# A change to a kernel

A Trainium2 kernel in raw Bass for eight cores. Each change is traced through the code before it is run; then its result is given, and at the end why.

## The inputs

From the reference program:

~~~python
D_MODEL = 1024
BATCH = 2
SEQ = 8192
DEPTH = 1
HEAD_DIM = 128
ATT_HEADS = 4
DILATED_PAIRS = ((128, 1), (512, 4), (2048, 16))
N_DIL_GROUPS = len(DILATED_PAIRS)
Q_W = N_DIL_GROUPS * ATT_HEADS * HEAD_DIM
KV_W = ATT_HEADS * HEAD_DIM
POOL_WINDOWS = (2, 4, 8, 16)
N_POOL_GROUPS = len(POOL_WINDOWS)
POOL_GROUP_DIM = 128
POOL_W = N_POOL_GROUPS * POOL_GROUP_DIM
MIX_W = KV_W + POOL_W
IN_W = Q_W + 2 * KV_W + POOL_W
BLOCK = 128
ROT_DIM = HEAD_DIM // 4
ROT_HALF = ROT_DIM // 2
ROPE_THETA = 500000.0
N_MEM = 256
X_HEADS = 4
X_W = X_HEADS * HEAD_DIM
D_FF = ((8 * D_MODEL // 3 + 255) // 256) * 256
EPS = 1e-6
NEG_INF = -1e30
kernel_name = "hybrid_pool_dilated_attn_block"
def setup_inputs(seed: int = 0) -> dict:
    key = jax.random.key(seed)
    ks = jax.random.split(key, 24)
    f32 = jnp.float32
    def w(k, shape, fan_in):
        return jax.random.normal(k, shape, f32) * (fan_in ** -0.5)
    def gain(k, shape):
        return 1.0 + 0.02 * jax.random.normal(k, shape, f32)
    x = jax.random.normal(ks[0], (BATCH, SEQ, D_MODEL), f32)
    mem = jax.random.normal(ks[1], (BATCH, N_MEM, D_MODEL), f32)
    offset = jax.random.randint(ks[2], (BATCH, 1), 0, 4096, dtype=jnp.int32)
    positions = jnp.arange(SEQ, dtype=jnp.int32)[None, :] + offset
    return {
        "x": x,
        "mem": mem,
        "positions": positions,
        "mix_norm_g": gain(ks[3], (DEPTH, D_MODEL)),
        "w_in": w(ks[4], (DEPTH, D_MODEL, IN_W), D_MODEL),
        "q_norm_g": gain(ks[5], (DEPTH, HEAD_DIM)),
        "k_norm_g": gain(ks[6], (DEPTH, HEAD_DIM)),
        "pool_w": w(ks[7], (DEPTH, N_POOL_GROUPS, POOL_GROUP_DIM, POOL_GROUP_DIM), POOL_GROUP_DIM),
        "pool_scale": gain(ks[8], (DEPTH, POOL_W)),
        "w_out": w(ks[9], (DEPTH, MIX_W, D_MODEL), MIX_W),
        "cross_norm_g": gain(ks[10], (DEPTH, D_MODEL)),
        "mem_norm_g": gain(ks[11], (DEPTH, D_MODEL)),
        "w_cq": w(ks[12], (DEPTH, D_MODEL, X_W), D_MODEL),
        "w_ckv": w(ks[13], (DEPTH, D_MODEL, 2 * X_W), D_MODEL),
        "cq_norm_g": gain(ks[14], (DEPTH, HEAD_DIM)),
        "ck_norm_g": gain(ks[15], (DEPTH, HEAD_DIM)),
        "w_co": w(ks[16], (DEPTH, X_W, D_MODEL), X_W),
        "ffn_norm_g": gain(ks[17], (DEPTH, D_MODEL)),
        "w_gate_up": w(ks[18], (DEPTH, D_MODEL, 2 * D_FF), D_MODEL),
        "w_down": w(ks[19], (DEPTH, D_FF, D_MODEL), D_FF),
    }
~~~

## The kernel

This version passes the check below. Parts that the changes do not touch are left out, as marked.

~~~python
import contextlib
import numpy as np
import concourse.bass as bass
import concourse.mybir as mybir
from concourse.bass_utils import run_bass_kernel_spmd
F32 = mybir.dt.float32
BF16 = mybir.dt.bfloat16
I32 = mybir.dt.int32
AF = mybir.ActivationFunctionType
ALU = mybir.AluOpType
N_CORES = 8
TOK = 2048
HALO = 2048
D = 1024
DFF = 2816
PI = float(np.pi)
ARENA_BYTES = 207 * 1024
KB = 1024
C_CROSS, C_MEM, C_FFN, C_CQ, C_CK, C_MIX = 0, 8, 16, 24, 25, 26
C_CQS, C_EPS = 34, 35
C_QG, C_KG = 36, 37
NCOL = 38
SC = float(128.0 ** -0.5)
EPSV = 1e-6
DBG = {}
def numbered(keys):
    return {k: i + 1 for i, k in enumerate(keys)}
UNITS = [(_T, "k") for _T in range(4)] + [(_T, "v") for _T in range(4)]
for _T in range(4, 32):
    if _T < 16:
        UNITS += [(_T, "k"), (_T, "v")]
    else:
        UNITS += [(_T, "v"), (_T, "q0"), (_T, "q1"), (_T, "q2"), (_T, "k")]
        if _T == 16:
            UNITS += [(15, "u"), (16, "u")]
        elif _T < 28:
            UNITS += [(_T, "u")]
        elif _T == 31:
            UNITS += [(t, "u") for t in range(28, 32)]
NU = len(UNITS)
UNIT = numbered(UNITS)
QK = numbered([u for u in UNITS if u[1] not in "uv"])
UU = numbered([u for u in UNITS if u[1] == "u"])
EARLY = UNITS.index((16, "v"))
def unit_bank(s):
    return s % 5 if s < EARLY else (2, 3, 4, 0, 1, 5)[(s - EARLY) % 6]
def bank_before(s):
    return max((r for r in range(s) if unit_bank(r) == unit_bank(s)), default=None)
PAIRS = []
W_SCALED = {8: 4, 9: 5, 10: 6, 11: 7, 12: 8, 13: 9, 14: 10, 15: 11}
for _T in range(32):
    PAIRS += [(_T, ("k",))] if _T < 16 else [(_T, ("q0", "q1")), (_T, ("q2", "k"))]
PAIR = numbered(PAIRS)
PAIR_OF = {(T, ws[-1]): (T, ws) for T, ws in PAIRS}
SLOTS = NU + 5
X_LOADS = [(0, 1), (1, 1), (2, 2)] + [(4 * b, 4) for b in range(1, 5)] + [(T, 2) for T in range(20, 32, 2)]
X_OF = {T0 + t: i for i, (T0, n) in enumerate(X_LOADS) for t in range(n)}
W_ORDER = [0, 1, 3, 4, 5, 2]
W_COL = {"k": 0, "v": 1, "u": 2, "q0": 3, "q1": 4, "q2": 5}
ATT = [(h, r4, g) for h in range(4) for r4 in range(4) for g in (2, 1, 0)]
NA = len(ATT)
LAG = 2
SLOTS_B = 18
def out_units(k):
    return [("o", 2 + k // 4, 2 * (k % 4)), ("o", 2 + k // 4, 2 * (k % 4) + 1)] if k < 8 else []
def cross_units(k):
    n = 2 * (k - 6)
    return [("c", n // 8, n % 8), ("c", n // 8, n % 8 + 1)] if 6 <= k < 16 else [("c", 2, oc) for oc in (4, 5, 6, 7)] if k == 16 else []
SUMS = [("o", tb, oc) for tb in range(2) for oc in range(8)]
# ... lines 70 to 73 left out
SUM = numbered(SUMS)
NORMS = ["mem", ("x", 0), ("x", 1), ("x", 2), ("x", 3), ("f", 0), ("f", 1), ("f", 2), ("f", 3)]
NORM = {n: i for i, n in enumerate(NORMS)}
NORM_SLOT = {("x", 1): 1, ("x", 2): 5, ("x", 3): 8, ("f", 0): 11, ("f", 1): 15}
SLOT_NORM = {k: n for n, k in NORM_SLOT.items()}
def norms_before_slot(k):
    return 2 + sum(1 for v in NORM_SLOT.values() if v < k)
def gu_buffer(j):
    return {0: 0, 1: 2}.get(j, 1 - j % 2)
def gu_loads(j):
    return sum(1 for i in range(j + 1) if gu_buffer(i) == gu_buffer(j))
def x_place(T):
    return 4096 * ((T // 4 + 2) % 3) + 1024 * (T % 4) if T < 16 else 2048 * ((T // 2 - 8) % 3) + 1024 * (T % 2)
def turn_bank(p):
    return 5 + p % 2 if p < 16 else 6
def pool_bank(T):
    return {30: 4, 31: 5}.get(T, 7)
def v_buffer(T):
    return T % 8 if T < 16 else T % 4
def v_stores(i, T=32):
    return 16 * sum(1 for t in range(T) if v_buffer(t) == i)
def turned_lag(T):
    return 6 if T < 31 else 5
def last_reader_of_x(T):
    return max(n for (t, _), n in UNIT.items() if t == T)
def scaled_counts(n):
    return (2 * (n + 1), 2 * (n + 1), 0) if n < 4 else (2 * (n + 1), 8 + n - 3, n - 3)
def build_program():
    nc = bass.Bass("TRN2", target_bir_lowering=False)
    dt = lambda name, shape, dtp, kind="ExternalInput": nc.dram_tensor(name, shape, dtp, kind=kind).ap()
# ... lines 104 to 125 left out
    with es:
        arena = es.enter_context(nc.sbuf_tensor("arena", [128, ARENA_BYTES // 4], F32))
        psall = es.enter_context(nc.psum_tensor("psall", [128, 8 * 512], F32))
        psb = [psall[:, i * 512:(i + 1) * 512] for i in range(8)]
        def sem(name):
            return es.enter_context(nc.semaphore(name))
        def view(off, nelem, dtp):
            sz = 2 if dtp == BF16 else 4
            assert off % 32 == 0, off
            nb = nelem * sz
            assert nb % 4 == 0 and off + nb <= ARENA_BYTES, (off, nb)
            v = arena[:, off // 4:(off + nb) // 4]
            if dtp != F32:
                v = v.bitcast(dtp)
            return v
        def ap2(v, p0, npart, col0, dims):
            pstride = v.ap[0][0]
            return bass.AP(v.tensor, v.offset + p0 * pstride + col0, [[pstride, npart]] + [list(d) for d in dims])
# ... lines 144 to 150 left out
        SS = view(6 * KB, 1024, F32)
# ... lines 152 to 154 left out
        SLAB = [28 * KB + h * 20 * KB for h in range(4)]
        KT = [view(SLAB[h], 4096, BF16) for h in range(4)]
        QT = [[view(SLAB[h] + 8 * KB + g * 4 * KB, 2048, BF16) for g in range(3)] for h in range(4)]
# ... lines 158 to 160 left out
        Z = 181 * KB + 256
# ... lines 162 to 184 left out
        VB = [164 * KB, 124 * KB]
# ... lines 186 to 213 left out
        ACTV = [183 * KB + 256 + 2 * f * KB if f < 8 else (124 + 2 * (f - 8)) * KB for f in range(22)]
# ... lines 215 to 219 left out
        outT_v = outT.rearrange("(k p) t -> p k t", p=128)
        def col(i):
            return cols[:, i:i + 1]
        def xs(T, kc):
            return xb[:, x_place(T) + kc * 128:x_place(T) + kc * 128 + 128]
        S0, RR, EP, SQ, RQ = 0, 32, 64, 96, 160
        def st(base, i, n=1):
            return stat[:, base + i:base + i + n]
        def hv(oc, tb):
            return hT[:, tb * 4096 + oc * 512: tb * 4096 + (oc + 1) * 512]
        l_x = [sem(f"l_x{i}") for i in range(len(X_LOADS))]
# ... lines 231 to 248 left out
        s_s0, s_ep, s_rrl, s_rr = [sem("s_" + n) for n in ("s0", "ep", "rrl", "rr")]
        s_sq, s_red, s_rql, s_rq, s_qs, s_rope, s_ropet = [sem("s_" + n) for n in ("sq", "red", "rql", "rq", "qs", "rope", "ropet")]
        s_vst, s_ust, s_dst, s_pooled = [sem("s_" + n) for n in ("vst", "ust", "dst", "pooled")]
# ... lines 252 to 297 left out
        def den_items(pt, g):
            if g == 2:
                return [(ap2(pt, 0, 128, hf * 128, [[256, 4], [1, 128]]), 0, [[1, 512]]) for hf in range(2)]
            if g == 1:
                return [(pt[:, 512:1024], 0, [[64, 2], [128, 4], [1, 64]]), (pt[:, 0:256], 32, [[128, 4], [1, 64]]),
                        (pt[:, 256:512], 0, [[96, 2], [128, 4], [1, 32]])]
            return [(pt[:, 0:512], 0, [[16, 8], [128, 4], [1, 16]]), (pt[:, 512:960], 8, [[16, 7], [128, 4], [1, 16]]),
                    (pt[:, 960:1024], 0, [[120, 2], [128, 4], [1, 8]])]
        GU = [(half, fg, fl, t2) for half in range(2) for fg in range(11)
              for fl, t2 in ([(0, 0), (1, 0), (0, 1), (1, 1)] if fg == 0 else [(0, 0), (0, 1), (1, 0), (1, 1)])]
        DN = [(half, og, ol, t2) for half in range(2) for og in range(4) for ol in range(2) for t2 in range(2)]
        def pe_program(pe):
            def unit(s):
# ... lines 311 to 316 left out
                if back is not None:
                    T5, what5 = UNITS[back]
                    if what5 == "v":
                        pe.wait_ge(s_vst, T5 + 1)
                    elif what5 == "u":
                        pe.wait_ge(s_ust, UU[(T5, what5)])
                    else:
                        pe.wait_ge(s_qs, QK[(T5, what5)])
                pe.wait_ge(l_x[X_OF[T]], 16)
                n0 = 2 * W_ORDER.index(c)
                new = UNITS.index(next(u for u in UNITS if u[1] == what)) == s
# ... lines 328 to 341 left out
            def gram(T):
                pe.wait_ge(l_x[X_OF[T]], 16)
                if T > 0:
                    pe.wait_ge(s_s0, T)
                for kc in range(8):
                    ins = pe.matmul(psb[7][:, 0:128], lhsT=xs(T, kc), rhs=xs(T, kc), start=kc == 0, stop=kc == 7)
                ins.then_inc(s_gram, 1)
# ... lines 349 to 362 left out
            def conv(T):
                first = T == 16
                if first:
                    pe.wait_ge(l_bm, 16)
                    pe.wait_ge(l_edge, 16)
                pe.wait_ge(s_ust, UU[(T, "u")])
                if first:
                    pe.wait_ge(s_s0, 17)
# ... lines 371 to 386 left out
            def pmm(T):
                if T == 16:
                    pe.wait_ge(s_poolw, 1)
                pe.wait_ge(s_dst, T - 15)
                for g in range(4):
                    ins = pe.matmul(psb[pool_bank(T)][:, g * 128:(g + 1) * 128], lhsT=poolw[:, g * 128:(g + 1) * 128],
                                    rhs=dst[T % 2][:, g * 128:(g + 1) * 128], start=True, stop=True)
                ins.then_inc(s_pmm, 1)
            def slot_rest(s):
                for back in (5, 3, 2):
                    if not 0 <= s - back < NU:
                        continue
                    u = UNITS[s - back]
                    if back == 5 and u in PAIR_OF:
                        turn(PAIR[PAIR_OF[u]] - 1)
                    if back == 3 and u[1] == "u" and u[0] >= 16:
                        pmm(u[0])
                    if back == 2 and u[1] == "u" and u[0] >= 16:
                        conv(u[0])
            seen = -1
            for s in range(NU):
                T = max(t for t, _ in UNITS[:s + 1])
# ... lines 409 to 414 left out
            def S_stage(u):
# ... lines 416 to 419 left out
                if u == 0:
                    pe.wait_ge(s_vst, 32)
                    pe.wait_ge(s_qs, len(QK))
                    pe.wait_ge(s_trA, 16)
                    pe.wait_ge(s_trD, 32)
                if u <= 1:
                    pe.wait_ge(s_ust, UU[(29 + 2 * u, "u")])
                for (pc, n, kst, qmv, _, _) in s_items(h, r4, g):
                    b = b0 + pc // 512
# ... lines 429 to 459 left out
            def sum_bank(u):
                x = SUM[u] - 1
                if x < 2:
                    pe.wait_ge(s_exp, NA)
                else:
                    pe.wait_ge(s_sum, x - 1)
                return psb[x % 2]
            def out_unit(tb, oc):
                bank = sum_bank(("o", tb, oc))
                if oc == 0:
                    pe.wait_ge(s_fin, 13 + tb)
                for kc in range(8):
                    if tb == 0 and oc == 0 and kc % 4 == 0:
                        pe.wait_ge(l_wout[kc // 4], 16)
                    src = attnT[:, kc * TOK + tb * 512: kc * TOK + tb * 512 + 512] if kc < 4 else \
                        pooled[:, (kc - 4) * TOK + tb * 512:(kc - 4) * TOK + tb * 512 + 512]
                    ins = pe.matmul(bank, lhsT=wout[:, kc * 1024 + oc * 128: kc * 1024 + oc * 128 + 128], rhs=src,
                                    start=kc == 0, stop=kc == 7)
                ins.then_inc(s_op, 1)
            def cross_out(tb, oc):
                bank = sum_bank(("c", tb, oc))
                if oc == 0:
                    pe.wait_ge(s_oc, 4 * (tb + 1))
                if tb == 0 and oc == 0:
                    pe.wait_ge(l_wco, 16)
                for kc in range(4):
                    ins = pe.matmul(bank, lhsT=wco[:, kc * 1024 + oc * 128: kc * 1024 + oc * 128 + 128],
                                    rhs=oc_[tb % 2][:, kc * 512:(kc + 1) * 512], start=kc == 0, stop=kc == 3)
                ins.then_inc(s_co, 1)
# ... lines 489 to 502 left out
            def mem_key(hh):
                if hh == 0:
                    pe.wait_ge(s_nrm, 8)
                if hh >= 2:
                    pe.wait_ge(s_kc, hh - 1)
                for kc in range(8):
                    if hh == 0 and kc % 4 == 0:
                        pe.wait_ge(l_wckv[kc // 4], 16)
                    ins = pe.matmul(psb[2 + hh % 2][:, 0:256], lhsT=wckv[:, kc * 1024 + hh * 128: kc * 1024 + hh * 128 + 128],
                                    rhs=memn[:, kc * 256:(kc + 1) * 256], start=kc == 0, stop=kc == 7)
                ins.then_inc(s_mk, 1)
            def mem_key_sums(hh):
                if hh >= 1:
                    pe.wait_ge(s_mkl, hh)
                pe.wait_ge(s_mksq, hh + 1)
                pe.matmul(psb[6][:, 0:256], lhsT=ones, rhs=msq[hh % 2], start=True, stop=True).then_inc(s_mkd, 1)
            def mem_value(mt):
                for kc in range(8):
                    ins = pe.matmul(psb[4 + mt], lhsT=memn[:, kc * 256 + mt * 128: kc * 256 + mt * 128 + 128],
                                    rhs=wckv[:, kc * 1024 + 512: kc * 1024 + 1024], start=kc == 0, stop=kc == 7)
                ins.then_inc(s_mv, 1)
# ... lines 524 to 536 left out
            def query_sums(k):
                if k == 0:
                    pe.wait_ge(s_mkl, 4)
                else:
                    pe.wait_ge(s_cql, k)
                pe.wait_ge(s_cqsq, k + 1)
                pe.matmul(psb[6], lhsT=ones, rhs=sqb[k % 2], start=True, stop=True).then_inc(s_cqd, 1)
            def scores(k, mt):
                hh = k % 4
                if k == 0 and mt == 0:
                    pe.wait_ge(s_vc, 1)
                if mt == 0:
                    pe.wait_ge(s_qc, k + 1)
                if 2 * k + mt > 0:
                    pe.wait_ge(s_cp, 2 * k + mt)
                pe.matmul(psb[4], lhsT=kcT[:, hh * 256 + mt * 128: hh * 256 + mt * 128 + 128], rhs=qc[k % 4],
                          start=True, stop=True).then_inc(s_cs, 1)
# ... lines 554 to 658 left out
        def turned_wait(pe, p):
            T, whats = PAIRS[p]
            if T < 16:
                pe.wait_ge(s_trD, p + 1)
            elif whats[0] == "q0":
                pe.wait_ge(s_trD, T + 1)
            else:
                pe.wait_ge(s_trA, T - 15)
        def act_program(act):
# ... lines 668 to 671 left out
            act.activation(out=ap2(SS, 0, 128, 16, ss3), in_=a3, func=AF.Sin)
            act.activation(out=ap2(SS, 0, 128, 0, ss3), in_=a3, func=AF.Sin, scale=-1.0)
            act.wait_ge(s_ang, 2)
            act.activation(out=cosT, in_=ang2, func=AF.Sin).then_inc(s_trig, 1)
            def scale_w(n, ks):
                c, hf = W_ORDER[n // 2], n % 2
                act.wait_ge(l_cols, 16)
                act.wait_ge(l_wst[n % 4], 16 * (n // 4 + 1))
                for k in ks:
                    kc = hf * 4 + k
                    act.activation(out=wch[c][:, kc * 512:(kc + 1) * 512], in_=wst[n % 4][:, k * 512:(k + 1) * 512],
                                   func=AF.Copy, scale=col(C_MIX + kc)).then_inc(s_wA, 1)
            scale_w(0, (1, 3))
            scale_w(1, (1, 3))
            def load_w(n):
                c, hf = W_ORDER[n // 2], n % 2
                nA, nD, nP = scaled_counts(n - 4)
                act.wait_ge(s_wA, nA)
                act.wait_ge(s_wD, nD)
                if nP:
                    act.wait_ge(s_wP, nP)
                act.dma_start(out=wst[n % 4], in_=w_in_d[c, hf]).then_inc(l_wst[n % 4], 16)
            def row_rms(T):
                i = T % 4
                if T >= 4:
                    act.wait_ge(s_vst, T - 3)
                act.wait_ge(s_init, 3)
                if T < 17:
                    act.wait_ge(s_s0, T + 1)
                else:
                    act.wait_ge(s_ms, T - 16)
                act.activation(out=st(RR, i), in_=st(S0, i), func=AF.Ln, bias=col(C_EPS),
                               scale=1.0 if T < 17 else 1.0 / D).then_inc(s_rrl, 1)
                act.wait_ge(s_rrl, T + 1)
                act.activation(out=st(RR, i), in_=st(RR, i), func=AF.Exp, scale=-0.5).then_inc(s_rr, 1)
            def row_square(T):
                i = T % 4
                act.wait_ge(l_row[(T + 1) % 2], 16 * ((T - 17) // 2 + 1))
                act.wait_ge(s_ep, T - 3)
                act.wait_ge(s_rrl, T - 3)
                act.activation(out=xrow[(T + 1) % 2], in_=xrow[(T + 1) % 2], func=AF.Square, accum_out=st(S0, i)).then_inc(s_ms, 1)
            def square(u):
                n = QK[u]
                act.wait_ge(s_unit, UNIT[u])
                if n > 2:
                    act.wait_ge(s_red, n - 2)
                act.activation(out=sqb1[(n - 1) % 2], in_=psb[unit_bank(UNIT[u] - 1)], func=AF.Square).then_inc(s_sq, 1)
            def inverse(p):
                T, whats = PAIRS[p]
                a = st(RQ, (p % 4) * 8, 4 * len(whats))
                act.wait_ge(s_red, QK[(T, whats[-1])])
                act.wait_ge(s_ep, T + 1)
                act.activation(out=a, in_=st(SQ, (p % 4) * 8, 4 * len(whats)), func=AF.Ln, bias=st(EP, T % 4)).then_inc(s_rql, 1)
                act.wait_ge(s_rql, p + 1)
                act.activation(out=a, in_=a, func=AF.Exp, scale=-0.5).then_inc(s_rq, 1)
            def turned(p):
                T, whats = PAIRS[p]
                if T < 16 or whats[0] == "q0":
                    return
                act.wait_ge(s_tr, p + 1)
                pb = psb[6].bitcast(BF16)
                act.activation(out=ap2(QT[0][2], 0, 128, 8 * (T - 16), [[10 * KB, 4], [128, 16], [1, 8]]),
                               in_=ap2(pb, 0, 128, 0, [[128, 4], [1, 16], [16, 8]]), func=AF.Copy, scale=col(C_QG))
                act.activation(out=ap2(KT[0], 0, 128, T * 128, [[10 * KB, 4], [1, 128]]),
                               in_=ap2(pb, 0, 128, 512, [[128, 4], [1, 128]]), func=AF.Copy, scale=col(C_KG)).then_inc(s_trA, 1)
            def evict(u):
                T, what = u
                act.wait_ge(s_unit, UNIT[u])
                act.wait_ge(s_rr, T + 1)
                if what == "v":
                    if T >= 8:
                        act.wait_ge(l_vst[v_buffer(T)], v_stores(v_buffer(T), T))
                    act.activation(out=vst[v_buffer(T)], in_=psb[unit_bank(UNIT[u] - 1)], func=AF.Copy,
                                   scale=st(RR, T % 4)).then_inc(s_vst, 1)
                else:
                    if T >= 18:
                        act.wait_ge(s_conv, min(T - 17, 16))
                    if T < 18:
                        act.wait_ge(l_vst[4 + T % 3], 32)
                    act.activation(out=ust[T % 3], in_=psb[unit_bank(UNIT[u] - 1)], func=AF.Copy,
                                   scale=st(RR, T % 4)).then_inc(s_ust, 1)
            def pool_in(T):
                act.wait_ge(s_conv, T - 15)
                if T >= 18:
                    act.wait_ge(s_pmm, T - 17)
                if T == 16:
                    act.wait_ge(l_vst[7], 32)
                act.activation(out=dst[T % 2], in_=psb[pool_bank(T)], func=AF.Copy).then_inc(s_dst, 1)
            def pool_out(T):
                act.wait_ge(s_pmm, T - 15)
                if T == 16:
                    act.wait_ge(s_poolw, 1)
                    act.wait_ge(s_trig, 1)
                act.activation(out=ap2(pooled, 0, 128, (T - 16) * 8, [[2048, 4], [128, 16], [1, 8]]),
                               in_=ap2(psb[pool_bank(T)], 0, 128, 0, [[128, 4], [8, 16], [1, 8]]), func=AF.Copy).then_inc(s_pooled, 1)
            def unit_at(s):
                return UNITS[s] if 0 <= s < NU else None
            def slot_rest(s):
                u = unit_at(s - 1)
                if u is not None and u[1] in "uv":
                    evict(u)
                elif u is not None:
                    square(u)
                for back in (6, 5):
                    w = unit_at(s - back)
                    if w in PAIR_OF and back == turned_lag(w[0]):
                        turned(PAIR[PAIR_OF[w]] - 1)
                for late, lag in ((0, 4), (1, 3)):
                    w = unit_at(s - lag)
                    if w is not None and w[1] == "u" and w[0] >= 16 and (w[0] >= 28) == bool(late):
                        pool_out(w[0])
                for late, lag in ((0, 3), (1, 2)):
                    w = unit_at(s - lag)
                    if w is not None and w[1] == "u" and w[0] >= 16 and (w[0] >= 28) == bool(late):
                        pool_in(w[0])
                if u in PAIR_OF:
                    inverse(PAIR[PAIR_OF[u]] - 1)
            seen = -1
            for s in range(NU):
                T = max(t for t, _ in UNITS[:s + 1])
                slot_rest(s)
                if T > seen:
                    seen = T
                    row_rms(T)
                if UNITS[s][1] == "q0" and 17 <= T < 31 or UNITS[s] == (16, "u"):
                    row_square(T + 1)
                if UNITS[s] == (3, "k"):
                    scale_w(2, (1, 3))
                    scale_w(3, (1, 3))
                if UNITS[s][1] == "k" and T in (4, 5):
                    load_w(2 * T - 4)
                    load_w(2 * T - 3)
                if UNITS[s][1] == "k" and T in (9, 10, 11, 12):
                    load_w(T - 1)
                if s + 1 < NU and UNITS[s][1] == "v" and T < 16:
                    if T in W_SCALED:
                        scale_w(W_SCALED[T], (0, 2))
            def den_inverse(c):
                if c == 0:
                    act.wait_ge(s_unit, NU)
                if c >= 2:
                    act.wait_ge(s_fin, c - 1)
                act.wait_ge(s_pv, 3 * c + 3)
                act.activation(out=rdt[c % 2], in_=psb[6 + c % 2], func=AF.Ln).then_inc(s_rdl, 1)
                act.wait_ge(s_rdl, c + 1)
                act.activation(out=rdt[c % 2], in_=rdt[c % 2], func=AF.Exp, scale=-1.0).then_inc(s_rd, 1)
            for u in range(NA):
                if u < 5:
# ... lines 820 to 825 left out
                b0 = 2 * (u % 2)
                act.activation(out=Pt[u % 4], in_=psall[:, b0 * 512:(b0 + 2) * 512], func=AF.Exp,
                               scale=float(128.0 ** 0.5)).then_inc(s_exp, 1)
                if u >= 5 and u % 3 == 2:
                    den_inverse((u - 5) // 3)
            den_inverse(15)
            def norm_root(name, n=512):
# ... lines 833 to 840 left out
                act.wait_ge(s_nmm, 8 * (i + 1))
                act.activation(out=rsd[i % 2][:, 0:n], in_=bank[:, 0:n], func=AF.Ln, bias=col(C_EPS), scale=1.0 / D).then_inc(s_rsl, 1)
                act.wait_ge(s_rsl, i + 1)
                act.activation(out=rsd[i % 2][:, 0:n], in_=rsd[i % 2][:, 0:n], func=AF.Exp, scale=-0.5).then_inc(s_rsd, 1)
            def mem_key(hh):
                act.wait_ge(s_mk, hh + 1)
                if hh >= 2:
                    act.wait_ge(s_mkd, hh - 1)
                act.activation(out=msq[hh % 2], in_=psb[2 + hh % 2][:, 0:256], func=AF.Square).then_inc(s_mksq, 1)
            def mem_root(hh):
                act.wait_ge(s_mkd, hh + 1)
                if hh >= 2:
                    act.wait_ge(s_kc, hh - 1)
                act.activation(out=msd[hh % 2], in_=psb[6][:, 0:256], func=AF.Ln, bias=col(C_EPS), scale=1.0 / 128).then_inc(s_mkl, 1)
                act.wait_ge(s_mkl, hh + 1)
                act.activation(out=msd[hh % 2], in_=msd[hh % 2], func=AF.Exp, scale=-0.5).then_inc(s_mkr, 1)
            def den_root(k):
                act.wait_ge(s_cpv, 2 * k + 2)
                if k >= 2:
                    act.wait_ge(s_oc, k - 1)
                act.activation(out=rdn[k % 2], in_=psb[7], func=AF.Ln).then_inc(s_crl, 1)
                act.wait_ge(s_crl, k + 1)
                act.activation(out=rdn[k % 2], in_=rdn[k % 2], func=AF.Exp, scale=-1.0).then_inc(s_crd, 1)
            def query_square(k):
                act.wait_ge(s_cq, k + 1)
                if k == 0:
                    act.wait_ge(s_mv, 2)
                if k >= 2:
                    act.wait_ge(s_cqd, k - 1)
                act.activation(out=sqb[k % 2], in_=psb[2 + k % 2], func=AF.Square).then_inc(s_cqsq, 1)
            def query_root(k):
                act.wait_ge(s_cqd, k + 1)
                if k >= 2:
                    act.wait_ge(s_qc, k - 1)
                act.activation(out=sdr[k % 2], in_=psb[6], func=AF.Ln, bias=col(C_EPS), scale=1.0 / 128).then_inc(s_cql, 1)
                act.wait_ge(s_cql, k + 1)
                act.activation(out=sdr[k % 2], in_=sdr[k % 2], func=AF.Exp, scale=-0.5).then_inc(s_cqr, 1)
            def score_exp(k, mt):
                j = 2 * k + mt
                act.wait_ge(s_cs, j + 1)
                if j >= 6:
                    act.wait_ge(s_cpv, j - 5)
                act.activation(out=Pc[j % 6], in_=psb[4], func=AF.Exp).then_inc(s_cp, 1)
            norm_root("mem", 256)
            mem_key(0)
# ... lines 886 to 920 left out
        def dve_program(dve):
            dve.memset(ones, 1.0).then_inc(s_init, 1)
            dve.wait_ge(l_cols, 16)
            dve.memset(cols[:, C_EPS:C_EPS + 1], EPSV).then_inc(s_init, 1)
            dve.memset(cols[0:32, C_QG:C_KG + 1], 1.0).then_inc(s_init, 1)
            C1 = 6.28125
            C2 = float(2 * np.pi - 6.28125)
            steps = [0]
            def chain(ins):
                steps[0] += 1
                ins.then_inc(s_angd, 1)
                dve.wait_ge(s_angd, steps[0])
# ... lines 933 to 949 left out
            def scale_w(n, ks):
                c, hf = W_ORDER[n // 2], n % 2
                dve.wait_ge(l_wst[n % 4], 16 * (n // 4 + 1))
                for k in ks:
                    kc = hf * 4 + k
                    dve.tensor_scalar(out=wch[c][:, kc * 512:(kc + 1) * 512], in0=wst[n % 4][:, k * 512:(k + 1) * 512],
                                      scalar1=col(C_MIX + kc), scalar2=None, op0=ALU.mult).then_inc(s_wD, 1)
            scale_w(0, (0, 2))
            scale_w(1, (0, 2))
            dve.tensor_scalar(out=cols[:, C_CQS:C_CQS + 1], in0=cols[:, C_CQ:C_CQ + 1], scalar1=SC, scalar2=None,
                              op0=ALU.mult).then_inc(s_cqs, 1)
            def row_sum(T):
                i = T % 4
                if T == 0:
                    dve.wait_ge(l_ident, 16)
                if T >= 4:
                    dve.wait_ge(s_rr, T - 3)
                    whats = ("k",) if T - 4 < 16 else ("q2", "k")
                    dve.wait_ge(s_rq, PAIR[(T - 4, whats)])
                if T < 17:
                    dve.wait_ge(s_gram, T + 1)
                    dve.scalar_tensor_tensor(out=junkD, in0=psb[7][:, 0:128], scalar=1.0 / D, in1=ident, op0=ALU.mult, op1=ALU.mult,
                                             accum_out=st(S0, i)).then_inc(s_s0, 1)
                    dve.wait_ge(s_s0, T + 1)
                else:
                    dve.wait_ge(s_ms, T - 16)
                dve.tensor_scalar(out=st(EP, i), in0=st(S0, i), scalar1=128 * EPSV if T < 17 else 128 * EPSV / D, scalar2=128 * EPSV * EPSV,
                                  op0=ALU.mult, op1=ALU.add).then_inc(s_ep, 1)
            def reduce(u):
                n = QK[u]
                T, what = u
                pair = next(p for p in PAIRS if p[0] == T and what in p[1])
                p, j = PAIR[pair] - 1, pair[1].index(what)
                dve.wait_ge(s_sq, n)
                if p >= 4:
                    dve.wait_ge(s_rql, p - 3)
                dve.tensor_reduce(out=st(SQ, (p % 4) * 8 + j * 4, 4), in_=sqb1[(n - 1) % 2].rearrange("p (h d) -> p h d", h=4),
                                  axis=mybir.AxisListType.X, op=ALU.add).then_inc(s_red, 1)
            def normed(p):
                T, whats = PAIRS[p]
                dve.wait_ge(s_rq, p + 1)
                if p >= 3:
                    dve.wait_ge(s_tr, p - 2)
                for j, what in enumerate(whats):
                    bank = unit_bank(UNIT[(T, what)] - 1)
                    dve.tensor_tensor(out=ap2(qs[p % 3], 0, 128, j * 512, [[128, 4], [1, 128]]),
                                      in0=ap2(psb[bank], 0, 128, 0, [[128, 4], [1, 128]]),
                                      in1=ap2(stat, 0, 128, RQ + (p % 4) * 8 + j * 4, [[1, 4], [0, 128]]), op=ALU.mult).then_inc(s_qs, 1)
            def turned(p):
# ... lines 999 to 1009 left out
                if T < 16:
                    dve.tensor_scalar(out=ap2(KT[0], 0, 128, T * 128, [[10 * KB, 4], [1, 128]]),
                                      in0=ap2(pb, 0, 128, 0, [[128, 4], [1, 128]]), scalar1=col(C_KG), scalar2=None,
                                      op0=ALU.mult).then_inc(s_trD, 1)
                else:
                    for g in range(2):
                        ins = dve.tensor_scalar(out=ap2(QT[0][g], 0, 128, 8 * (T - 16), [[10 * KB, 4], [128, 16], [1, 8]]),
                                                in0=ap2(pb, 0, 128, g * 512, [[128, 4], [1, 16], [16, 8]]), scalar1=col(C_QG),
                                                scalar2=None, op0=ALU.mult)
                    ins.then_inc(s_trD, 1)
            def slot_rest(s):
                if 2 <= s < NU + 2 and UNITS[s - 2] in PAIR_OF:
                    normed(PAIR[PAIR_OF[UNITS[s - 2]]] - 1)
                if 1 <= s < NU + 1 and UNITS[s - 1][1] not in "uv":
                    reduce(UNITS[s - 1])
                for back in (6, 5):
                    if 0 <= s - back < NU and UNITS[s - back] in PAIR_OF and back == turned_lag(UNITS[s - back][0]):
                        turned(PAIR[PAIR_OF[UNITS[s - back]]] - 1)
            seen = -1
            for s in range(NU):
                T = max(t for t, _ in UNITS[:s + 1])
                slot_rest(s)
                if T > seen:
                    seen = T
                    row_sum(T)
                if UNITS[s] == (3, "k"):
                    scale_w(2, (0, 2))
                    scale_w(3, (0, 2))
                if UNITS[s][1] == "v" and T < 16:
                    if T in W_SCALED:
                        scale_w(W_SCALED[T], (1,))
                    if T == 15:
                        dve.wait_ge(l_psc, 16)
                        dve.wait_ge(l_pwf, 16)
                        dve.tensor_tensor(out=poolw, in0=pwf, in1=psc, op=ALU.mult).then_inc(s_poolw, 1)
            def mask(u):
                h, r4, g = ATT[u]
                pt = Pt[u % 4]
# ... lines 1048 to 1062 left out
            def finish(c):
                h, r4 = c // 4, c % 4
                if c == 0:
                    dve.wait_ge(s_unit, NU)
                dve.wait_ge(s_rd, c + 1)
                dve.tensor_tensor(out=attnT[:, h * 2048 + r4 * 512:h * 2048 + (r4 + 1) * 512], in0=psb[4 + c % 2], in1=rdt[c % 2],
                                  op=ALU.mult).then_inc(s_fin, 1)
# ... lines 1070 to 1076 left out
            def add(u):
                kind, tb, oc = u
                if kind == "o":
                    if oc == 0:
                        dve.wait_ge(l_h[tb], 16)
                    dve.wait_ge(s_op, 8 * tb + oc + 1)
                else:
                    dve.wait_ge(s_co, 8 * tb + oc + 1)
                dve.tensor_tensor(out=hv(oc, tb), in0=psb[(SUM[u] - 1) % 2], in1=hv(oc, tb), op=ALU.add).then_inc(s_sum, 1)
            def norm_mul(name, kc, dst_, src, gcol, n=512):
                i = NORM[name]
                if kc == 0:
                    dve.wait_ge(s_rsd, i + 1)
                dve.scalar_tensor_tensor(out=dst_, in0=src, scalar=col(gcol + kc), in1=rsd[i % 2][:, 0:n], op0=ALU.mult,
                                         op1=ALU.mult).then_inc(s_nrm, 1)
            def cross_mul(tb, kcs):
                for kc in kcs:
                    if kc == 0 and tb >= 2:
                        dve.wait_ge(s_cq, 4 * (tb - 1))
                    norm_mul(("x", tb), kc, hn[tb % 2][:, kc * 512:(kc + 1) * 512], hv(kc, tb), C_CROSS)
            def mem_mul(kcs):
                for kc in kcs:
                    norm_mul("mem", kc, memn[:, kc * 256:(kc + 1) * 256], memf[:, kc * 256:(kc + 1) * 256], C_MEM, 256)
            def ffn_mul(tb, kcs):
                for kc in kcs:
                    if kc == 0 and tb == 0:
                        dve.wait_ge(s_op, 32)
                    if kc == 0 and tb == 2:
                        dve.wait_ge(s_u, 44)
                    norm_mul(("f", tb), kc, hnh[:, kc * 1024 + tb % 2 * 512: kc * 1024 + tb % 2 * 512 + 512], hv(kc, tb), C_FFN)
            def key(hh):
                dve.wait_ge(s_mkr, hh + 1)
                dve.scalar_tensor_tensor(out=kcT[:, hh * 256:(hh + 1) * 256], in0=psb[2 + hh % 2][:, 0:256], scalar=col(C_CK),
                                         in1=msd[hh % 2], op0=ALU.mult, op1=ALU.mult).then_inc(s_kc, 1)
            def query(k):
                if k == 0:
                    dve.wait_ge(s_cqs, 1)
                if k >= 4:
                    dve.wait_ge(s_cs, 2 * (k - 3))
                dve.wait_ge(s_cqr, k + 1)
                dve.scalar_tensor_tensor(out=qc[k % 4], in0=psb[2 + k % 2], scalar=col(C_CQS), in1=sdr[k % 2],
                                         op0=ALU.mult, op1=ALU.mult).then_inc(s_qc, 1)
            def crossed(k):
                tb, hh = k // 4, k % 4
                if k == 0:
                    dve.wait_ge(s_mkd, 4)
                if hh == 0 and tb >= 2:
                    dve.wait_ge(s_co, 8 * (tb - 1))
                dve.wait_ge(s_crd, k + 1)
                dve.tensor_tensor(out=oc_[tb % 2][:, hh * 512:(hh + 1) * 512], in0=psb[5], in1=rdn[k % 2],
                                  op=ALU.mult).then_inc(s_oc, 1)
# ... lines 1128 to 1165 left out
            def down(on):
                half, og, ol, t2 = DN[on]
                tb = half * 2 + t2
                oc = og * 2 + ol
                if on >= 3:
                    dve.wait_ge(l_ost[on % 3], 16 * (on // 3))
                dve.wait_ge(s_dn, on + 1)
                dve.tensor_tensor(out=ost[on % 3], in0=psb[on % 2], in1=hv(oc, tb), op=ALU.add).then_inc(s_ost, 1)
# ... lines 1174 to 1193 left out
        def pool_program(pool):
            def wload(out, in_, s):
                pool.dma_start(out=out, in_=in_, max_dma_last_dim=4096).then_inc(s, 16)
            def load_x(i):
                T0, n = X_LOADS[i]
                o = xb[:, x_place(T0):x_place(T0) + n * 1024].rearrange("p (t c) -> p t c", t=n)
                if 12 <= T0 < 22:
                    pool.wait_ge(s_unit, max(last_reader_of_x(t) for t in range(T0 - 12, T0 - 12 + n)))
                elif T0 >= 22:
                    pool.wait_ge(s_unit, max(last_reader_of_x(t) for t in (T0 - 6, T0 - 5)))
                pool.dma_start(out=o, in_=xt_d[T0:T0 + n].rearrange("t p c -> p t c")).then_inc(l_x[i], 16)
            load_x(0)
            wload(ident, cb_d, l_ident)
            load_x(1)
            load_x(2)
            load_x(3)
            load_x(4)
            def scale_w(n, ks):
                c, hf = W_ORDER[n // 2], n % 2
                pool.wait_ge(l_cols, 16)
                pool.wait_ge(l_wst[n % 4], 16 * (n // 4 + 1))
                for k in ks:
                    kc = hf * 4 + k
                    pool.tensor_scalar(out=wch[c][:, kc * 512:(kc + 1) * 512], in0=wst[n % 4][:, k * 512:(k + 1) * 512],
                                       scalar1=col(C_MIX + kc), scalar2=None, op0=ALU.mult).then_inc(s_wP, 1)
            def rope(p):
                T, whats = PAIRS[p]
                nh = 4 * len(whats)
                q_, tg, t1, t2 = qs[p % 3], rt1[0], rt1[1], rt2[p % 2]
                src = ap2(q_, 0, 128, 0, [[128, nh], [16, 2], [1, 16]])
# ... lines 1224 to 1238 left out
                pool.tensor_tensor(out=ap2(t1, 0, 128, 0, t3), in0=ap2(tg, 0, 128, 0, t3), in1=cc, op=ALU.mult).then_inc(s_ropet, 1)
                pool.tensor_tensor(out=ap2(t2, 0, 128, 0, t3), in0=swp, in1=sn, op=ALU.mult).then_inc(s_ropet, 1)
                pool.wait_ge(s_ropet, 3 * p + 3)
                pool.tensor_tensor(out=src, in0=ap2(t1, 0, 128, 0, t3), in1=ap2(t2, 0, 128, 0, t3), op=ALU.add).then_inc(s_rope, 1)
            def slot_rest(s):
                if 0 <= s - 2 < NU and UNITS[s - 2] in PAIR_OF:
                    rope(PAIR[PAIR_OF[UNITS[s - 2]]] - 1)
            seen = -1
            for s in range(NU):
                T = max(t for t, _ in UNITS[:s + 1])
                if T > seen:
                    seen = T
                    if T % 4 == 1 and 3 <= T // 4 + 2 < 6:
                        load_x(X_OF[4 * (T // 4 + 2)])
                    if T % 2 and 19 <= T <= 27:
                        load_x(X_OF[T + 3])
                    if T == 18:
                        wload(mk16, mask_d[:, 0:256], l_mk16)
                        wload(mk4, mask_d[:, 256:1280], l_mk4)
                        wload(mk1_0, mask_d[:, 1280:2304], l_mk10)
                slot_rest(s)
                if UNITS[s][1] == "v" and T < 16:
                    if T in W_SCALED:
                        scale_w(W_SCALED[T], (3,))
                    if T == 8:
                        wload(Bm, bm_d[:, 0:1024], l_bm)
                        wload(Bedge, bm_d[:, 1024:1152], l_edge)
            slot_rest(NU)
            slot_rest(NU + 1)
            pool.wait_ge(s_unit, NU)
            wload(view(142 * KB, 3072, BF16), mask_d[:, 2304:5376], l_mk1)
            pool.wait_ge(s_tr, len(PAIRS))
            pool.wait_ge(s_rope, len(PAIRS))
            pool.wait_ge(s_conv, 16)
# ... lines 1273 to 1283 left out
            def square(name, kc, src, n=512):
                i = NORM[name]
                if i > 0:
                    pool.wait_ge(s_nmm, 8 * (i - 1) + kc + 1)
                pool.tensor_tensor(out=rsq[kc][:, 0:n], in0=src, in1=src, op=ALU.mult).then_inc(s_nsq, 1)
            def out_squares(tb):
                for kc in range(8):
                    pool.wait_ge(s_sum, SUM[("o", tb, kc)])
                    square(("x", tb), kc, hv(kc, tb))
            def cross_squares(tb, kcs=range(8)):
                for kc in kcs:
                    pool.wait_ge(s_sum, SUM[("c", tb, kc)])
                    square(("f", tb), kc, hv(kc, tb))
# ... lines 1297 to 1302 left out
            def load_gu(j):
                if j == 0:
                    pool.wait_ge(s_nrm, 8)
                if j == 1:
                    pool.wait_ge(s_op, 32)
                if j == 2:
                    pool.wait_ge(s_cq, 16)
                if j == 3:
                    pool.wait_ge(s_u, 4)
                if j >= 4:
                    pool.wait_ge(s_u, 4 * (j - 1))
                wload(wgu[gu_buffer(j)], w_gu_d[j % 11], l_wgu[gu_buffer(j)])
            def load_dn(m):
                if m == 0:
                    pool.wait_ge(s_op, 32)
                if m == 1:
                    pool.wait_ge(s_co, 32)
                if m >= 2:
                    pool.wait_ge(s_dn, 4 * (m - 1))
                wload(wdn[m % 2], w_d_d[m % 4], l_wdn[m % 2])
# ... lines 1323 to 1342 left out
        def sp_program(sp):
            def load_w(n):
                c, hf = W_ORDER[n // 2], n % 2
                sp.dma_start(out=wst[n % 4], in_=w_in_d[c, hf]).then_inc(l_wst[n % 4], 16)
            def store_v(T):
                sp.wait_ge(s_vst, T + 1)
                sp.dma_start(out=v_dram[:, T * 128:(T + 1) * 128, :].rearrange("h t d -> t h d"),
                             in_=vst[v_buffer(T)].rearrange("p (h d) -> p h d", h=4)).then_inc(l_vst[v_buffer(T)], 16)
            def load_row(T):
                if T < 19:
                    sp.wait_ge(s_unit, last_reader_of_x(13 if T == 17 else 15))
                else:
                    sp.wait_ge(s_ms, T - 18)
                sp.dma_start(out=xrow[(T + 1) % 2], in_=xn_d[T - 16]).then_inc(l_row[(T + 1) % 2], 16)
            sp.dma_start(out=tab, in_=tab_d).then_inc(l_tab, 16)
            sp.dma_start(out=cols, in_=cols_d).then_inc(l_cols, 16)
            load_w(0)
            load_w(1)
            sp.wait_ge(l_x[1], 16)
            load_w(2)
            load_w(3)
            for T in range(32):
                store_v(T)
                if T == 14:
                    load_row(17)
                if 16 <= T < 30:
                    load_row(T + 2)
                if T == 8:
                    sp.wait_ge(s_ang, 2)
                    sp.dma_start(out=psc, in_=psc_d).then_inc(l_psc, 16)
                    sp.dma_start(out=pwf, in_=pw_d).then_inc(l_pwf, 16)
            def load_v(h):
                i = h % 2
                vd = v_dram[h]
                if h == 0:
                    for b in range(8):
                        sp.wait_ge(l_vst[b], v_stores(b))
                if h == 0:
                    sp.wait_ge(s_ms, 15)
                if h <= 1:
                    sp.wait_ge(s_unit, max(last_reader_of_x(t) for t in range(20, 28)))
                if h == 1:
                    sp.wait_ge(s_unit, NU)
                if h >= 2:
                    sp.wait_ge(s_pv, 12 * (h - 1))
                sp.dma_start(out=v16[i].rearrange("p (a c) -> p a c", a=2),
                             in_=vd.rearrange("(a p r) d -> p a (r d)", a=2, r=16)).then_inc(l_v16[i], 16)
                sp.dma_start(out=v4[i].rearrange("p (a c) -> p a c", a=5),
                             in_=vd[1536:4096].rearrange("(a p r) d -> p a (r d)", a=5, r=4)).then_inc(l_v4[i], 16)
                sp.dma_start(out=v1[i].rearrange("p (a c) -> p a c", a=17),
                             in_=vd[1920:4096].rearrange("(a p) d -> p a d", a=17)).then_inc(l_v1[i], 16)
            def load_h(tb):
                sp.wait_ge(s_S, 12 * min(tb + 2, 4))
                sp.dma_start(out=hT[:, tb * 4096:(tb + 1) * 4096], in_=xr_d[tb]).then_inc(l_h[tb], 16)
            load_v(0)
            load_v(1)
# ... lines 1399 to 1401 left out
            load_h(1)
            sp.wait_ge(s_pv, 36)
            sp.dma_start(out=memf, in_=mem_d).then_inc(l_memf, 16)
            load_h(2)
            load_h(3)
            for on, (half, og, ol, t2) in enumerate(DN):
                oc, tb = og * 2 + ol, half * 2 + t2
                sp.wait_ge(s_ost, on + 1)
                sp.dma_start(out=outT_v[:, oc, tb * 512:(tb + 1) * 512], in_=ost[on % 3]).then_inc(l_ost[on % 3], 16)
            for i in range(3):
                sp.wait_ge(l_ost[i], 16 * len(range(i, 32, 3)))
        s_angd = sem("s_angd")
        with nc.Block() as block:
            @block.tensor
            def _(e):
                pe_program(e)
            @block.scalar
            def _(e):
                act_program(e)
            @block.vector
            def _(e):
                dve_program(e)
            @block.gpsimd
            def _(e):
                pool_program(e)
            @block.sync
            def _(e):
                sp_program(e)
    return nc
def _tile_w(w, ncols_group):
    K, N = w.shape
    kc = K // 128
    ng = N // ncols_group
    t = w.reshape(kc, 128, ng, ncols_group).transpose(2, 1, 0, 3).reshape(ng, 128, kc * ncols_group)
    return np.ascontiguousarray(t)
def _order(n):
    return np.arange(n).reshape(n // 16, 4, 4).transpose(2, 1, 0).reshape(n)
# ... lines 1439 to 1459 left out
    def ok(qrel):
        d = qrel[None, :] - k
        return ((d >= 0) & (d <= 128)).astype(f32)
# ... lines 1463 to 1486 left out
_NC_CACHE = {}
def kernel(x, mem, positions, mix_norm_g, w_in, q_norm_g, k_norm_g, pool_w, pool_scale, w_out,
# ... lines 1489 to 1493 left out
    B, S, _ = x.shape
# ... lines 1495 to 1511 left out
    def colmat(v):
        v = np.asarray(v, f32).reshape(-1)
        return v.reshape(-1, 128).T
# ... lines 1515 to 1561 left out
~~~

## The check

Each version is built for the chip and then run in the instruction-level simulator with its race detector on. The run must end, and the outputs must be finite and agree with the reference within bounds. A version can fail by a data race, a semaphore race, a deadlock, NaN or inf, wrong values, a read of memory that it has not written, or a refusal by the build. The simulator fills memory that was never written with NaN and refuses most reads of bytes that still belong to an earlier tile.

## Change 1, to the kernel above

~~~diff
--- before.py
+++ after.py
@@ -25,8 +25,8 @@
 DBG = {}
 def numbered(keys):
     return {k: i + 1 for i, k in enumerate(keys)}
-UNITS = [(_T, "k") for _T in range(4)] + [(_T, "v") for _T in range(4)]
-for _T in range(4, 32):
+UNITS = [(_T, "k") for _T in range(8)] + [(_T, "v") for _T in range(8)]
+for _T in range(8, 32):
     if _T < 16:
         UNITS += [(_T, "k"), (_T, "v")]
     else:
@@ -53,7 +53,7 @@
 PAIR = numbered(PAIRS)
 PAIR_OF = {(T, ws[-1]): (T, ws) for T, ws in PAIRS}
 SLOTS = NU + 5
-X_LOADS = [(0, 1), (1, 1), (2, 2)] + [(4 * b, 4) for b in range(1, 5)] + [(T, 2) for T in range(20, 32, 2)]
+X_LOADS = [(0, 1), (1, 1), (2, 2), (4, 2), (6, 2)] + [(4 * b, 4) for b in range(2, 5)] + [(T, 2) for T in range(20, 32, 2)]
 X_OF = {T0 + t: i for i, (T0, n) in enumerate(X_LOADS) for t in range(n)}
 W_ORDER = [0, 1, 3, 4, 5, 2]
 W_COL = {"k": 0, "v": 1, "u": 2, "q0": 3, "q1": 4, "q2": 5}
@@ -693,17 +693,18 @@
                 act.dma_start(out=wst[n % 4], in_=w_in_d[c, hf]).then_inc(l_wst[n % 4], 16)
             def row_rms(T):
                 i = T % 4
-                if T >= 4:
-                    act.wait_ge(s_vst, T - 3)
+                if T >= 8:
+                    act.wait_ge(s_vst, T - 7)
                 act.wait_ge(s_init, 3)
                 if T < 17:
                     act.wait_ge(s_s0, T + 1)
                 else:
                     act.wait_ge(s_ms, T - 16)
-                act.activation(out=st(RR, i), in_=st(S0, i), func=AF.Ln, bias=col(C_EPS),
+                rr = st(RR, T % 8)
+                act.activation(out=rr, in_=st(S0, i), func=AF.Ln, bias=col(C_EPS),
                                scale=1.0 if T < 17 else 1.0 / D).then_inc(s_rrl, 1)
                 act.wait_ge(s_rrl, T + 1)
-                act.activation(out=st(RR, i), in_=st(RR, i), func=AF.Exp, scale=-0.5).then_inc(s_rr, 1)
+                act.activation(out=rr, in_=rr, func=AF.Exp, scale=-0.5).then_inc(s_rr, 1)
             def row_square(T):
                 i = T % 4
                 act.wait_ge(l_row[(T + 1) % 2], 16 * ((T - 17) // 2 + 1))
@@ -742,14 +743,14 @@
                     if T >= 8:
                         act.wait_ge(l_vst[v_buffer(T)], v_stores(v_buffer(T), T))
                     act.activation(out=vst[v_buffer(T)], in_=psb[unit_bank(UNIT[u] - 1)], func=AF.Copy,
-                                   scale=st(RR, T % 4)).then_inc(s_vst, 1)
+                                   scale=st(RR, T % 8)).then_inc(s_vst, 1)
                 else:
                     if T >= 18:
                         act.wait_ge(s_conv, min(T - 17, 16))
                     if T < 18:
                         act.wait_ge(l_vst[4 + T % 3], 32)
                     act.activation(out=ust[T % 3], in_=psb[unit_bank(UNIT[u] - 1)], func=AF.Copy,
-                                   scale=st(RR, T % 4)).then_inc(s_ust, 1)
+                                   scale=st(RR, T % 8)).then_inc(s_ust, 1)
             def pool_in(T):
                 act.wait_ge(s_conv, T - 15)
                 if T >= 18:
@@ -795,12 +796,12 @@
                     row_rms(T)
                 if UNITS[s][1] == "q0" and 17 <= T < 31 or UNITS[s] == (16, "u"):
                     row_square(T + 1)
-                if UNITS[s] == (3, "k"):
+                if UNITS[s] == (7, "k"):
                     scale_w(2, (1, 3))
                     scale_w(3, (1, 3))
-                if UNITS[s][1] == "k" and T in (4, 5):
-                    load_w(2 * T - 4)
-                    load_w(2 * T - 3)
+                if UNITS[s] in ((1, "v"), (3, "v")):
+                    load_w(UNITS[s][0] + 3)
+                    load_w(UNITS[s][0] + 4)
                 if UNITS[s][1] == "k" and T in (9, 10, 11, 12):
                     load_w(T - 1)
                 if s + 1 < NU and UNITS[s][1] == "v" and T < 16:
@@ -1032,7 +1033,7 @@
                 if T > seen:
                     seen = T
                     row_sum(T)
-                if UNITS[s] == (3, "k"):
+                if UNITS[s] == (7, "k"):
                     scale_w(2, (0, 2))
                     scale_w(3, (0, 2))
                 if UNITS[s][1] == "v" and T < 16:
@@ -1208,6 +1209,7 @@
             load_x(2)
             load_x(3)
             load_x(4)
+            assert X_LOADS[5] == (8, 4)
             def scale_w(n, ks):
                 c, hf = W_ORDER[n // 2], n % 2
                 pool.wait_ge(l_cols, 16)
@@ -1248,8 +1250,8 @@
                 T = max(t for t, _ in UNITS[:s + 1])
                 if T > seen:
                     seen = T
-                    if T % 4 == 1 and 3 <= T // 4 + 2 < 6:
-                        load_x(X_OF[4 * (T // 4 + 2)])
+                    if T in (9, 13):
+                        load_x(X_OF[T + 7])
                     if T % 2 and 19 <= T <= 27:
                         load_x(X_OF[T + 3])
                     if T == 18:
@@ -1257,6 +1259,10 @@
                         wload(mk4, mask_d[:, 256:1280], l_mk4)
                         wload(mk1_0, mask_d[:, 1280:2304], l_mk10)
                 slot_rest(s)
+                if UNITS[s] == (6, "k"):
+                    load_x(X_OF[8])
+                if UNITS[s] == (4, "v"):
+                    load_x(X_OF[12])
                 if UNITS[s][1] == "v" and T < 16:
                     if T in W_SCALED:
                         scale_w(W_SCALED[T], (3,))
@@ -1358,7 +1364,7 @@
             sp.dma_start(out=cols, in_=cols_d).then_inc(l_cols, 16)
             load_w(0)
             load_w(1)
-            sp.wait_ge(l_x[1], 16)
+            sp.wait_ge(l_x[2], 16)
             load_w(2)
             load_w(3)
             for T in range(32):
~~~

### Trace

1. The hunks in order.
   - UNITS: k0..k7, then v0..v7, then k,v pairs for T 8..15. This moves `UNIT`, `QK`, `PAIR` and `unit_bank` (banks 0–4).
   - X_LOADS: (4,4) becomes (4,2),(6,2), giving one more `l_x` semaphore and shifted indices.
   - `row_rms` and `evict`: RR slots go from T%4 to T%8, and the `s_vst` wait from T-3 to T-7.
   - ACT: `scale_w(2)`, `scale_w(3)` move to (7,k), and `load_w(4..7)` to (1,v) and (3,v).
   - DVE: `scale_w(2)`, `scale_w(3)` move to (7,k).
   - Pool: an assert, new places for the loads of T8 and T12, and a rewritten condition for those of T16 and T20.
   - SP: the wait before `load_w(2)` is on `l_x[2]`.

2. Indices. Before, T=16 began at 4+4+24 = 32; now at 8+8+16 = 32. So `EARLY` stays 32 and units from 32 on are unchanged; (8,k) is 16 and (8,v) is 17, as before. `QK` and `PAIR` keep k(T) at T+1, and v order stays 0..31, so `s_vst` counts, `v_buffer` and `store_v` keep their meaning.

3. Does any test on `T = max(...)` fire wrongly in the v run? At indices 8..15, T is 7. `W_SCALED` starts at 8, and the `T == 8` loads and `T == 15` pool-weight product need larger T. No extra trigger.

4. PSUM banks, s%5. Unit 5 (k5, bank 0) waits `s_qs` ≥ 1 through `pe.wait_ge(s_qs, QK[(T5, what5)])`. Unit 8 (v0, bank 3) waits for k3, unit 12 (v4, bank 2) for k7, unit 13 (v5, bank 3) for `s_vst` ≥ 1. `normed` follows `s_rq`, which follows `s_red`, which follows `s_sq`, so the ACT square of that bank is finished too. Closed.

5. Can eight consecutive k units deadlock through the three `qs` buffers? `normed(p)` sits in DVE slot p+2 and for p ≥ 3 waits `s_tr` ≥ p-2, meaning turn(p-3), which PE issues in slot p+2. PE unit p+5 needs normed(p), three slots later. For p=3: turn(0) in PE slot 5, normed(3) in DVE slot 5, unit 8 in PE slot 8. For p=7: turn(4) in PE slot 9, normed(7) in DVE slot 9, unit 12 in PE slot 12. `turned(p)` is in DVE slot p+6 and `turn(p)` in PE slot p+5; a bank wait on `turned(p-2)` points at DVE slot p+4, whose preceding normed(p+2) needs turn(p-1), in PE slot p+4. No backward edge.

6. The gram chain at one T per slot: `row_sum(T)` waits `s_rr` ≥ T-3 (ACT slot T-4) and `s_rq` for pair T-4 (ACT slot T-3), both earlier. `gram(T)` waits `s_s0` ≥ T, from DVE slot T-1, whose normed(T-3) needs turn(T-6) in PE slot T-1. With gram(T) in slot T there is no cycle. The PE loop lines that place gram are left out, so a lookahead there cannot be excluded.

7. Small statistics. S0 and EP remain T%4; `row_sum` waits above cover row_rms(T-4) reading S0 and inverse(T-4) reading EP. RQ and SQ are p%4: `reduce` waits `s_rql` ≥ p-3; inverse(p) waits `s_red` for p, and that reduce follows normed(p-4) on the DVE by several instructions and waits. Closed.

8. RR. T%8 uses columns 32..39, below EP at 64. row_rms(4..7) write new columns before v0..v3 are evicted, so the old T-3 wait, which would have stalled here, is not needed. row_rms(8) in ACT slot 16 rewrites column 32 after `s_vst` ≥ 1; v0 is evicted in ACT slot 9. Last: row_rms(31) waits `s_vst` ≥ 24, which is v23. For u units, (15,u) reads column 7, next rewritten by row_rms(23); (28..31,u) read columns 4..7, which nothing rewrites afterwards. Both printed readers changed to T%8 with the writer, and they wait `s_rr` ≥ T+1.

9. Weights. ACT `scale_w(2)`, `scale_w(3)` in slot 7 take `s_wA` from 4 to 8; the DVE does the same for `s_wD`. v0 is unit 8, after slot 7 on both engines, and slot 7 there needs only PE work through slot 7 (gram 7, turn 2). `load_w(4)` and `load_w(5)` at slot 9 wait for (2,2) and (4,4); `load_w(6)` and `load_w(7)` at slot 11 for (6,6) and (8,8). Numbers: 1+3, 1+4, 3+3, 3+4, so 4..7 once each. `scale_w(4)` at (8,v) waits `l_wst[0]` ≥ 32, issued long before. Two DMAs on one `l_wst` are separated by the scale that waited for the first. Closed.

10. X indices: T8→5, T12→6, T16→7, T20→8, T22→9. The start issues 0..4 (T0..7); (4,2) goes to column 0 and (6,2) to 2048, contiguous as before. (6,k) issues 5, (4,v) 6, T=9 issues 7, T=13 issues 8, odd T 19..27 issue T0 = 22..30. Each load is issued once.

11. Overwrites in `xb`. T8–11 land at 4096, first printed use of that part, no wait needed. T12–15 land at 8192 over T0–3: `load_x(6)` waits `s_unit` ≥ UNIT[(3,v)] = 12, at pool slot 12. T16–19 at 0 wait for v7, unit count 16, at pool slot 18. T20,21 at 4096 wait for v9. The grams of those tiles are needed by the rr scale and inverse well before, and the Trainium skill's tensor-engine page says matmuls complete in program order.

12. Could the pool's wait at slot 12 hang? rope(7) is in slot 9, so all eight k pairs are already roped; unit 11 needs normed(6), which needs turn(3) in PE slot 8. No cycle. T8 is issued in pool slot 6, after rope(4), long before PE slot 16. SP waiting on `l_x[2]` depends only on an unconditional pool load.

13. New operands: RR columns are fp32 [128,1] scales as before; X DMAs keep their form with n=2. One extra semaphore against the 256 on the core, of which some are reserved; the full count cannot be formed, as some declarations are left out.

14. Weighing: no printed line yields a fault. The riskiest new access is row_rms writing eight rotating RR columns while v evictions lag by up to eight tiles; `act.wait_ge(s_vst, T - 7)` with matching T%8 readers closes it. Next is the dense k run, closed by the three-slot slack in step 5. What remains is the hidden PE placement of gram and the hidden waits in `unit` and `turn`. The forecast is a pass.

Verdict before the run: it passes the check (chance of passing: 87 in 100).

### Result

The version passed the check. It also gave the right result on a Trainium2 chip.

## Why change 1 passed

A near version deadlocked:

~~~text
DeadlockException: Deadlock detected!
simulate(): machine quiescent with 5 timeline(s) still parked — deadlock:
  Core 0: PE is stuck at I-1028 (EventSemaphore, just before kernel.py:339): l_x8 (Sem108) is 0 and must be >= 16. Nothing found on this core adds to it.
  Core 0: DVE is stuck at I-9244 (EventSemaphore, just before kernel.py:987): s_sq (Sem182) is 32 and must be >= 33. ACT I-7433 (Activation, kernel.py:719) would add 1, but comes 10 instructions after I-7423, where ACT is stuck; 47 more instructions would add to it.
[cut]
~~~

From that version to this one:

~~~diff
--- before.py
+++ after.py
@@ -1251,6 +1251,6 @@
                 if T > seen:
                     seen = T
-                    if T == 9:
-                        load_x(X_OF[16])
+                    if T in (9, 13):
+                        load_x(X_OF[T + 7])
                     if T % 2 and 19 <= T <= 27:
                         load_x(X_OF[T + 3])
~~~

The likeliest place to break is the hand-written schedule of X loads. Splitting one entry of `X_LOADS` shifts the indices, and the Pool triggers are rewritten: the start issues loads 0 to 4, `(6, "k")` issues 5 and `(4, "v")` issues 6. Then `if T in (9, 13): load_x(X_OF[T + 7])` issues 7 (tile 16) and 8 (tile 20), and odd T from 19 to 27 issues 9 to 13. All 14 loads are issued once.

The near version has only `if T == 9` with `load_x(X_OF[16])`, so load 8 is never issued. Its message says so: PE waits for `l_x8` to be at least 16, it is 0, and nothing on the core adds to it. The DVE wait follows from it: 16 early k units and 4 units for each of tiles 16 to 19 make `s_sq` 32, and 33 is the first q unit of tile 20.

The rule comes from the code and the message: a waited semaphore needs an incrementer.

The other main risk, eight RR columns under late v evictions, is held by `act.wait_ge(s_vst, T - 7)` and by readers that also use `T % 8`.

The trace in hindsight. The forecast was right. One step has a slip that does not change the verdict: step 1 says that the change moves `QK` and `PAIR`, but k(T) keeps T+1 in both, as step 2 says. Only `UNIT` moves, and with it the bank of each moved unit but k5; the function `unit_bank` itself is unchanged. Step 10 decided the case the near version tests: it maps tile 20 to load 8, has T=13 issue it and counts each load once; step 11 places that load at 4096 behind v9, unit count 20. Steps 5 and 12 find no cycle, and the passing run bears them out. Steps 5, 6 and 12 rest partly on left-out lines of `turn`, `unit` and the placement of gram, as step 14 partly admits. Step 7 closes the RQ reuse by `s_red`: inverse(p) waits for a reduce that follows normed(p-4) on the DVE; the race detector reported nothing there. The pass settles the doubts about hidden waits for the check, and the chip gave the right result.

To carry over. When a change splits or shifts a table of loads that hand-written triggers issue, list every table index against the trigger that issues it, and confirm each waited index is issued exactly once and after the last reader of the place it overwrites.
